# A change to a kernel

A Trainium2 kernel in raw Bass. Each change is traced through the code before it is run; then its result is given, and at the end why.

## The inputs

From the reference program:

~~~python
D_MODEL = 1024
BATCH = 1
SEQ = 256
DEPTH = 1
DEC_BATCH = 8
DEC_SEQ = 8
PAST_LEN = 1024
PAGE_SIZE = 128
HEAD_DIM = 64
NSA_HEADS = D_MODEL // 128
NSA_KV_GROUPS = 2
NSA_REP = NSA_HEADS // NSA_KV_GROUPS
CMP_BLOCK = 32
CMP_STRIDE = 16
CMP_HIDDEN = 2 * HEAD_DIM
SEL_BLOCK = 64
N_SEL = 16
WINDOW = 512
DIFF_HEADS = D_MODEL // 256
DIFF_DV = 2 * HEAD_DIM
ROT_DIM = HEAD_DIM // 4
ROPE_THETA = 500000.0
N_EXPERTS = 32
TOP_K = 4
D_FF = D_MODEL
SWIGLU_LIMIT = 7.0
SWIGLU_ALPHA = 1.702
RMS_EPS = 1e-5
Q_BLOCK = 128
SEL_Q_BLOCK = 32
EXPERT_BLOCK = 128
FORCE_BONUS = 1e4
SCALE = HEAD_DIM ** -0.5
Q_NSA_W = NSA_HEADS * HEAD_DIM
KV_NSA_W = 2 * NSA_KV_GROUPS * HEAD_DIM
GATE_NSA_W = 3 * NSA_HEADS
Q_DIFF_W = DIFF_HEADS * 2 * HEAD_DIM
V_DIFF_W = DIFF_HEADS * DIFF_DV
IN_COLS = Q_NSA_W + 3 * KV_NSA_W + GATE_NSA_W + 2 * Q_DIFF_W + V_DIFF_W + 2 * D_MODEL
kernel_name = 'nsa_diffattn_gated_moe_step'
~~~

The reference program's inputs, by name, type and shape:

~~~text
x_prompt: float32 [1, 256, 1024]
x_sample: float32 [8, 8, 1024]
cache_cmp_kv: float32 [1, 80, 128, 2, 2, 64]
cache_sel_kv: float32 [1, 80, 128, 2, 2, 64]
state_win_kv: float32 [1, 8, 512, 2, 2, 64]
cache_diff_k: float32 [1, 80, 128, 4, 2, 64]
cache_diff_v: float32 [1, 80, 128, 4, 128]
page_table: int32 [8, 8]
norm_mix: float32 [1, 1024]
w_in: float32 [1, 1024, 4888]
cmp_pe: float32 [1, 2, 32, 64]
w_cmp1: float32 [1, 2, 2048, 128]
w_cmp2: float32 [1, 2, 128, 64]
diff_lambda: float32 [1, 4, 64]
diff_subln: float32 [1, 128]
w_br_nsa: float32 [1, 512, 1024]
w_br_diff: float32 [1, 512, 1024]
w_out: float32 [1, 1024, 1024]
norm_ffn: float32 [1, 1024]
w_router: float32 [1, 1024, 32]
b_router: float32 [1, 32]
w_gate_up: float32 [1, 32, 1024, 2048]
b_gate_up: float32 [1, 32, 2048]
w_down: float32 [1, 32, 1024, 1024]
b_down: float32 [1, 32, 1024]
norm_final: float32 [1024]
~~~

## The kernel

This version passes the check below. Parts that the changes do not touch are left out, as marked.

~~~python
import numpy as np
import concourse.bass as bass
from concourse import mybir
from contextlib import ExitStack
F32 = mybir.dt.float32
BF16 = mybir.dt.bfloat16
I32 = mybir.dt.int32
U32 = mybir.dt.uint32
ALU = mybir.AluOpType
ACT = mybir.ActivationFunctionType
AX = mybir.AxisListType.X
D = 1024
KD = D // 128
SEQ = 256
NB, NT = 8, 8
NS = NB * NT
NTOK = SEQ + NS
ROWS = (128, 128, NS)
# ... lines 19 to 29 left out
NE, TOPK, DFF = 32, 4, 1024
# ... lines 31 to 36 left out
P_CMP, P_SEL, P_WIN, P_GN, P_KD, P_VD, PW = 0, 256, 512, 768, 792, 1304, 1816
BS = 64
NBLK_OVER = 20
NBLK = NE + NBLK_OVER
def shape_constants():
# ... lines 42 to 57 left out
    kb, kt = np.arange(NS) // NT, np.arange(NS) % NT
    t = p % NT
    nsa = np.full((128, NB // 2, NS), NEG)
    for i in range(NB // 2):
        b = 2 * i + p // 64
        nsa[:, i] = np.where((kb[None] == b[:, None]) & (kt[None] <= t[:, None]), 0, NEG)
    a["newn"] = nsa.reshape(128, -1)
    dif = np.full((128, NB, NS), NEG)
    for b in range(NB):
        dif[:, b] = np.where((kb[None] == b) & (kt[None] <= t[:, None]), 0, NEG)
    a["newd"] = dif.reshape(128, -1)
    a["oldw"] = np.where(np.arange(NT)[None] > t[:, None], 0, NEG)
    a["rsum"] = (p[:, None] // 32 == p[None] // 32) & (t[:, None] == t[None])
    row, col = p[:, None], p[None]
    own = (row // 32 == col // 32) & (col % 32 < NT)
    a["c0"] = own & (row % 32 == col % 32)
    a["c1"] = own & (row % 32 == col % 32 + NT)
    a["blk"] = np.tile(np.arange(1, PAST // SB - 1), (128, 1))
    a["phase"] = p[:, None] == (col % 16) * 8 + col // 16
    d = {}
    d["lower"] = row < col
    d["ones"] = np.ones((128, 128))
    d["before"] = np.where((row < col) & (row < NE), 1, 0)[:, :NE]
    d["expert"] = np.tile(np.arange(NE), (128, 1))
    d["over"] = np.tile(np.arange(NBLK_OVER), (128, 1))
    d["pairs"] = np.tile(2 * np.arange(NBLK_OVER // 2), (128, 1))
    d["pmod"] = (p % NE)[:, None]
    d["pair128"] = np.tile(2 * BS * np.arange(1, NBLK // 2), (128, 1))
    d["token"] = np.tile(np.arange(NTOK), (128, 1))
    d["pair"] = np.tile(np.arange(NBLK // 2), (128, 1))
    d["tokid"] = np.stack([p, 128 + p, SEQ + p], 1)
    out = []
    for group in (a, d):
        at, where = 0, {}
        for name, v in group.items():
            where[name] = (at, v.shape[1])
            at += v.shape[1]
        out += [np.ascontiguousarray(np.concatenate([np.asarray(v, f) for v in group.values()], 1)), where]
    return out
class Steps:
    def __init__(self, eng, own, primed=()):
        self.eng, self.default, self.base, self.last = eng, own, {}, None
        self.n = {s.name: 1 for s in primed}
    def __call__(self, ins, sem=None):
        sem = sem or self.default
        self.n[sem.name] = self.n.get(sem.name, 0) + 1
        ins.then_inc(sem, 1)
        self.last = (sem, self.n[sem.name])
# ... lines 106 to 114 stand in the diff
            got = self.n.get(s, 0) - self.start.get(s, 0)
            assert got == k, (s, got, k, {q: self.n[q] - self.start.get(q, 0) for q in self.n})
            self.n[s] = self.start.get(s, 0) + (trips * k if trips else 0)
        self.base, self.last = {}, None
def build(nc, io, const_a, at_a, const_b, at_b):
    ctx = ExitStack()
    with ctx:
        sem = lambda name: ctx.enter_context(nc.semaphore(name))
        arena = ctx.enter_context(nc.sbuf_tensor("arena", [128, 53200], F32))
        PS = ctx.enter_context(nc.psum_tensor("PS", [128, 8 * 512], F32))
        def at(off, *dims):
            n = int(np.prod(dims))
            v = arena[:, off:off + n]
            if len(dims) == 2:
                return v.rearrange("p (a b) -> p a b", b=dims[1])
            if len(dims) == 3:
                return v.rearrange("p (a b c) -> p a b c", b=dims[1], c=dims[2])
            if len(dims) == 4:
                return v.rearrange("p (a b c d) -> p a b c d", b=dims[1], c=dims[2], d=dims[3])
            return v
        def bank(k, n=512, off=0):
            return PS[:, 512 * k + off:512 * k + off + n]
        wslot = [at(4096 * s, KD, 512) for s in range(4)]
        sel_raw = at(0, 2, NPAGE, 256)
        win_raw = at(4096, 2, WIN // PAGE, 256)
        dv_raw = [[at(6144 + 512 * j, 512) for j in range(NPAGE)],
                  [at(34304 + 512 * j if j < NPAGE - 1 else 30720, 512) for j in range(NPAGE)]]
        w1 = at(10240, 2, CB // 2, 128)
        xin = at(18432, 3, D)
        hrows = at(18432, 3, 256)
        cmpT = at(18432, 4, 2, CS // 2, PAST // CS)
        kdT = at(18432, 4, PAST)
        xnT = at(22528, KD, NTOK)
        ropet = [at(25088 + 384 * k, 384) for k in range(4)]
        ebuf = at(22528, 2048)
        ptb = at(24576, 2048)
        qraw, qrot, qdif = (at(26624 + 1536 * k, 3, 512) for k in range(3))
        ons, ods = at(19456, 2, 512), at(20480, 2, 4, 128)
        pvt = at(21504, 512)
        cmp_raw = at(14336, NPAGE, 512)
        dk_raw = at(26624, NPAGE, 512)
        qTraw, qTrot, qTd = (at(31232 + 1024 * k, 4, SEQ) for k in range(3))
        winT, selT = at(31232, 2, WIN), at(32256, 2, PAST)
        proj = at(34304, 3, PW)
        onT, odT = at(39752, 4, NTOK), at(41032, 4, NTOK)
# ... lines 160 to 188 left out
        gate_dram = nc.dram_tensor("gate_scratch", [NS, 24], F32, kind="Internal").ap()
# ... lines 190 to 244 left out
        def pe_projection(pe, pairs, first, xnT=xnT):
            for n, (j0, j1) in enumerate(pairs):
                q = first + n
# ... lines 248 to 286 left out
        SELW, WINW = PAST + NS, WIN + NS
# ... lines 288 to 304 left out
        def sync_attention(sp, early):
# ... lines 306 to 308 left out
            def cmp_pages(i, first=False):
                for b in range(2):
                    for k in range(4):
                        for h in range(2):
                            pg = page_of(sp, i, b, 2 * k + h)
                            if h == 0 and not first:
# ... lines 315 to 318 left out
            def sel_win_pages(i, first=False):
                for b in range(2):
                    for k in range(2):
                        for h in range(4):
                            pg = page_of(sp, i, b, 4 * k + h)
                            if b + k + h == 0 and not first:
# ... lines 325 to 328 left out
            def dk_pages(i, b, first=False):
                for pg in range(NPAGE):
                    page = page_of(sp, i, b, pg)
                    if not first:
# ... lines 333 to 340 left out
            with sp.Fori(1, PAIRS_OF_SEQ) as i:
# ... lines 342 to 347 left out
        def pool_attention(pool, st):
            vd_d = io["cache_diff_v"][0].rearrange("n p h e -> n p (h e)")
            def values_in(i, b, first=False):
                for pg in range(NPAGE):
                    page = page_of(pool, i, b, pg)
                    if pg == 0 and not first:
                        past(pool, l_pv, i * 3 + (0 if b else -2))
                    pool.dma_start(dv_raw[b][pg], vd_d[bass.ds(page, 1)].rearrange("a p n -> (a p) n")).then_inc(dv_in[2 * b + pg // 4], 16)
            def queries_of(i, first=False):
                if not first:
# ... lines 358 to 368 left out
            with pool.Fori(1, PAIRS_OF_SEQ) as i:
# ... lines 370 to 373 left out
        def pe_attention(pe):
            out_done(pe, G_END - 1)
            with pe.Fori(0, PAIRS_OF_SEQ) as i:
                def tp(n, items, order=ident):
# ... lines 378 to 381 left out
                    for src, col in items:
# ... lines 383 to 402 left out
                def dif_values(b):
# ... lines 404 to 412 left out
                    for j in range(NPAGE + 1):
                        for h in range(4):
# ... lines 415 to 417 left out
                            else:
                                last = nc.tensor.matmul(out, ptl[0:NS, J_NEW, 32 * h:32 * h + 32], proj[0:NS, 2, P_VD + 128 * h:P_VD + 128 * h + 128], start=False, stop=True)
# ... lines 420 to 478 left out
                for br, n, j0 in ((1, NPAGE, 0), (2, WIN // PAGE, J_WIN), (0, 0, 0)):
                    raw = sel_raw if br == 1 else win_raw
                    for j in range(n + 1):
                        for b in range(2):
                            for g in range(2):
# ... lines 484 to 488 left out
                                elif br:
                                    base = (P_SEL if br == 1 else P_WIN) + 128 + 64 * g
                                    last = nc.tensor.matmul(out, ptl[0:NS, J_NEW + br - 1, r0:r0 + 32], proj[0:NS, 2, base:base + 64],
# ... lines 492 to 502 left out
        def l_evac(eng, st, i, n, which, copy):
# ... lines 504 to 531 left out
            elif n == G_P + 3:
                st(copy(ptl[0:NS, J_NEW:J_NEW + 2, :], s4[0:NS, 0:2]))
# ... lines 534 to 545 left out
            else:
# ... lines 547 to 551 left out
                else:
                    st(copy(ptl[0:NS, J_NEW, :], src[0:NS, 0:128]), l_out[which])
# ... lines 554 to 557 left out
        def act_attention(act, st):
            copy = lambda d, s: nc.scalar.activation(d, s, ACT.Copy)
            before, st = st, Steps(act, l_act, primed)
            with act.Fori(0, PAIRS_OF_SEQ) as i:
                st.enter(i, ACT_PER_TURN)
# ... lines 563 to 593 left out
        def dve_attention(dve, st):
# ... lines 595 to 597 left out
            with dve.Fori(0, PAIRS_OF_SEQ) as i:
                st.enter(i, DVE_PER_TURN)
# ... lines 600 to 605 left out
                def dif_mask(b):
                    past(dve, l_sc, i * 3 + 1 + 2 * b)
                    newd = const("newd", NB, NS)[:, bass.ds(2 * i + b, 1), :].rearrange("p a n -> p (a n)")
                    st(V.tensor_tensor(s_new, s_new, newd, ALU.add))
# ... lines 610 to 631 left out
                newn = const("newn", NB // 2, NS)[:, bass.ds(i, 1), :].rearrange("p a n -> p (a n)")
                st(V.tensor_tensor(s_new, s_new, newn, ALU.add))
                negmax(1, s_cmp)
                st(V.tensor_tensor(s_win[:, 0:NT], s_win[:, 0:NT], const("oldw"), ALU.add))
                st(V.tensor_tensor(s_win[:, WIN:WINW], s_win[:, WIN:WINW], newn, ALU.add))
# ... lines 637 to 647 left out
                st(V.tensor_tensor(mass, pgs[:, 4:4 + 4 * n14].rearrange("p (a b) -> p a b", b=4),
                                   pgs[:, 3:3 + 4 * n14].rearrange("p (a b) -> p a b", b=4), ALU.add))
# ... lines 650 to 661 left out
                st(V.tensor_tensor(mid, mid, dropm.unsqueeze(2).to_broadcast([128, n14, SB]), ALU.add))
# ... lines 663 to 678 left out
                st(V.scalar_tensor_tensor(osm[:, 0:64], pv_nsa[:, 1], lcf[:, 2:3], osm[:, 0:64], ALU.mult, ALU.add))
                st.own()
                st(V.scalar_tensor_tensor(osm[:, 0:64], pv_nsa[:, 2], lcf[:, 0:1], osm[:, 0:64], ALU.mult, ALU.add))
# ... lines 682 to 688 left out
                st(V.tensor_scalar(lvar, lsum[:, 5:7], 1.0 / 128, EPS, ALU.mult, ALU.add), l_var)
# ... lines 690 to 699 left out
        x5 = at(33280, 3, D)
# ... lines 701 to 707 left out
        g1, sg1, u1, av = (at(27648 + 512 * k, 512) for k in range(4))
# ... lines 709 to 756 left out
        pick_ready, pick_full, hg_ready = sem("pick_ready"), sem("pick_full"), sem("hg_ready")
# ... lines 758 to 760 left out
        e_used = sem("e_used")
        bias_row = [sem(f"bias_row{u}") for u in range(2)]
        x_tp, x_out, g_full, u_full, g1_ready, sg_ready, a_ready, a_tp, a_out, yb_full, y_ready = (
            sem(n) for n in ("x_tp", "x_out", "g_full", "u_full", "g1_ready", "sg_ready", "a_ready",
                             "a_tp", "a_out", "yb_full", "y_ready"))
        comb_full, comb_added, spread_ready = sem("comb_full"), sem("comb_added"), sem("spread_ready")
        sq8, var8, root8, out_ready, out_stored = (sem(n) for n in ("sq8", "var8", "root8", "out_ready", "out_stored"))
        dx, sum_ready = sem("dve_experts_own"), sem("sum_ready")
        primed += [x_tp, yb_full, a_out, a_ready, y_ready, spread_ready]
        comb = [PS[:, 6 * 512:8 * 512], PS[:, 2 * 512:6 * 512].rearrange("p (a n) -> p a n", n=1024)[:, :, 0:512]]
        V3 = [(t, nh) for t in range(3) for nh in range(2)]
        def m_out_done(eng, n):
            eng.wait_ge(m_out[0], n // 2 + 1)
            if n >= 1:
                eng.wait_ge(m_out[1], (n + 1) // 2)
        wgu = io["w_gate_up"][0].rearrange("e (p k) n -> e p k n", k=KD)
        wdn = io["w_down"][0].rearrange("e (h p k) n -> e p h k n", h=2, k=4)
        def block_weights(eng, e, s, u):
            role, j = s // 4, s % 4
            dst, arrival = wring[role][:, 2 * j:2 * j + 2, :], e_in[s]
            if role < 2:
                src = wgu[e, :, 2 * j:2 * j + 2, D * role:D * role + D]
            else:
                src = wdn[e, :, j // 2, 2 * (j % 2):2 * (j % 2) + 2, :]
                if u:
                    dst, arrival = wdown2[j], e2_in[j]
            if not isinstance(e, int):
                src = src.rearrange("a p k n -> (a p) k n")
            eng.dma_start(dst, src).then_inc(arrival, 16)
        GATE_UP, DOWN = range(8), range(8, 12)
        def sync_merge(sp):
            def gate_chunk(j):
                c0, w = CHUNKS[j]
                sp.dma_start(chunk_at(j), w_in[:, :, c0:c0 + w]).then_inc(w_arrived[CHUNK_SLOT[j]], 16)
            sp.wait_ge(l_hid, PAIRS_OF_SEQ)
            gate_chunk(6)
            gate_chunk(7)
            past(sp, l_pv, PAIRS_OF_SEQ * 3 - 1)
            gate_chunk(8)
            load(sp, "xn5", xnT5.rearrange("p k n -> p (k n)"), xn_dram)
            past(sp, l_sc, PAIRS_OF_SEQ * 3)
            gate_chunk(9)
            past(sp, l_tp, PAIRS_OF_SEQ * L_TP)
            past(sp, l_out[1], PAIRS_OF_SEQ * L_TP // 2)
            load(sp, "late", cstb, io["const_b"])
            load(sp, "late", gffn, io["norm_ffn"].rearrange("a (p k) -> p (a k)", k=KD))
            load(sp, "late", wr, io["w_router"][0].rearrange("(p k) e -> p k e", k=KD))
            load(sp, "late", rb, io["b_router"].to_broadcast([128, NE]))
            load(sp, "late", nfin, io["norm_final"].rearrange("(a n) -> a n", a=1).to_broadcast([128, D]))
            for s in range(3):
                load(sp, "bias", b32[32 * s:32 * s + 32, 0:2 * D], io["b_gate_up"][0])
                load(sp, "bias", b32[32 * s:32 * s + 32, 2 * D:3 * D], io["b_down"][0])
            sp.wait_ge(pj_full, 20)
            load(sp, "br", br_n, io["w_br_nsa"][0].rearrange("(k p) n -> p k n", p=128))
            load(sp, "br", br_d, io["w_br_diff"][0].rearrange("(k p) n -> p k n", p=128))
            sp.wait_ge(pj_full, 25)
            for t in range(3):
                load(sp, "late", x5[0:ROWS[t], t, :], x_rows[t])
            load(sp, "wout", w_out, io["w_out"][0].rearrange("(k p) n -> p k n", p=128))
            sp.wait_ge(br_full, 5)
            for s in GATE_UP:
                block_weights(sp, 0, s, 0)
            sp.wait_ge(z_full, 5)
            for s in DOWN:
                block_weights(sp, 0, s, 0)
            sp.wait_ge(bias_ready, 1)
            for s in DOWN:
                block_weights(sp, 1, s, 1)
            for s in GATE_UP:
                sp.wait_ge(e_used, s + 1)
                block_weights(sp, 1, s, 1)
            AFTER = (-16, -8, -12)
            def pair_weights(i, experts):
                for u in range(2):
                    for role in range(3):
# ... lines 836 to 842 stand in the diff
            with sp.If(more > 0):
                with sp.Fori(NE // 2, more + NE // 2) as i:
                    e2 = [sp.value_load(ebi[0:1, bass.ds(2 * i + u, 1)], min_val=0, max_val=NE - 1) for u in range(2)]
                    pair_weights(i, [bass.ds(e, 1) for e in e2])
            yp, ys = io["y_prompt"][0], io["y_sample"].rearrange("b t d -> (b t) d")
            for t in range(3):
                sp.wait_ge(out_ready, t + 1)
                sp.dma_start(yp[128 * t:128 * t + 128] if t < 2 else ys, x5[0:ROWS[t], t, :]).then_inc(out_stored, 16)
            sp.wait_ge(out_stored, 48)
        def pool_moe(pool, st):
            G = nc.gpsimd
            pool.wait_ge(l_odn, PAIRS_OF_SEQ)
            G.memset(pad, 0.0).then_inc(pool_clear, 1)
            def bias_rows(u, b):
                G.tensor_copy(bsel[u][0:96], b.to_broadcast([96, BS])).then_inc(bias_row[u], 1)
            pool.wait_ge(hot_ready, 1)
            for u in range(2):
                bias_rows(u, ohb[0:96, u:u + 1])
            pool.wait_ge(blocks_ready, 1)
            more = pool.value_load(novi[0:1, 0:1], min_val=0, max_val=NBLK_OVER // 2)
            with pool.Fori(0, more + NE // 2) as i:
                for u in range(2):
                    past(pool, yb_full, i * 2 + (u + 1))
                    bias_rows(u, ohb[0:96, bass.ds(2 * i + (u + 2), 1)])
        def pe_merge(pe):
            def tp(n, items):
                if n >= 2:
                    pe.wait_ge(m_out[n % 2], n // 2)
                for src, col in items:
                    r, c = src.shape[0], src.free_size()
                    last = nc.tensor.transpose(bank(n % 2)[0:c, col:col + r], src, ident[0:r, 0:r])
                last.then_inc(m_tp, 1)
            l_out_done(pe, PAIRS_OF_SEQ - 1, L_TP - 1)
            arrived(pe, "xn5")
            pe_projection(pe, PAIRS[3:5], 3, xnT5)
            arrived(pe, "br")
            arrived(pe, "br")
            for e in range(2):
                pe.wait_ge(pj_out[e], 15)
            for v in range(5):
                if v >= 3:
                    pe.wait_ge(m_done, v - 2)
                b = 2 + 2 * (v % 3)
                for src, w, bb in ((onT, br_n, b), (odT, br_d, b + 1)):
                    for k in range(4):
# ... lines 888 to 896 left out
            def out_proj(v):
                m_out_done(pe, 2 * (v // 2) + 1)
# ... lines 899 to 908 left out
            def logits(t):
                m_out_done(pe, 7 + 2 * t)
# ... lines 911 to 936 left out
            nc.tensor.matmul(bank(4)[:, 0:NE], nb[0:NE], dispatch_const("before")[0:NE], start=True, stop=True)
            nc.tensor.matmul(bank(4)[:, NE:NE + 1], nb[0:NE], dispatch_const("ones")[0:NE, 0:1], start=True, stop=True).then_inc(ov_full, 1)
            def spread_out(i, t):
# ... lines 940 to 942 left out
                else:
                    out = comb[t].rearrange("p (h n) -> p h n", h=2) if t == 0 else comb[t]
# ... lines 945 to 947 left out
            def picked(p):
                pe.wait_ge(pick_ready, p + 1)
                for t in range(3):
                    for h in range(2):
                        last = nc.tensor.matmul(bank(h), pick[0:ROWS[t], t], hn[t][0:ROWS[t], 512 * h:512 * h + 512], start=(t == 0), stop=(t == 2))
                last.then_inc(pick_full, 1)
            def rows_t(p):
                for k in range(KD):
                    if k % 4 == 0:
                        pe.wait_ge(hg_ready, p * 2 + (k // 4 + 1))
                    last = nc.tensor.transpose(bank(k // 4)[:, 128 * (k % 4):128 * (k % 4) + 128], hg[:, 128 * k:128 * k + 128], ident)
                last.then_inc(x_tp, 1)
            def slot_marks():
                pe.wait_ge(marks_ready, 1)
                for a in range(12):
                    r = ROWS[a // TOPK]
                    last = nc.tensor.matmul(bank(7)[:, 0:NBLK], at_slot[0:r, a], pair_tg[0:r, a].rearrange("p q c -> p (q c)"), start=(a == 0), stop=(a == 11))
                last.then_inc(m_tp, 1)
            def gate_or_up(i, u, role):
                b, full = 2 + 2 * role + u, (g_full, u_full)[role]
                if role == 0:
                    pe.wait_ge(bias_row[u], i + 1)
                for k in range(KD):
                    if k % 2 == 0:
                        pe.wait_ge(e_in[4 * role + k // 2], i * 32 + (e_base[4 * role + k // 2] + 16 * (u + 1)))
                    for h in range(2):
                        last = nc.tensor.matmul(bank(b)[64 * h:64 * h + 64], hTm[:, k, BS * u:BS * u + BS], wring[role][:, k, 512 * h:512 * h + 512],
                                                start=(k == 0), stop=False)
                    if k % 2:
                        last.then_inc(e_used, 1)
                for h in range(2):
                    last = nc.tensor.matmul(bank(b)[64 * h:64 * h + 64], bsel[u][0:96, 0:BS], bias16[0:96, D * role + 512 * h:D * role + 512 * h + 512],
                                            start=False, stop=True)
                last.then_inc(full, 1)
            def acts_t(i, u):
                past(pe, a_ready, i * 2 + (u + 1))
                for k in range(4):
                    last = nc.tensor.transpose(bank(1 + 2 * u)[:, 128 * k:128 * k + 128], av[:, k:512:4], ident)
                last.then_inc(a_tp, 1)
            def down(i, u):
                past(pe, a_out, i * 2 + (u + 1))
                for c in range(KD):
                    if c % 2 == 0:
                        pe.wait_ge(e2_in[c // 2] if u else e_in[8 + c // 2], i * 16 + (16 + (0 if u else e_base[8 + c // 2])))
                    for h in range(2):
                        last = nc.tensor.matmul(bank(6 + u)[64 * h:64 * h + 64], aT[u][:, c % 4, 64 * (c // 4):64 * (c // 4) + 64],
                                                (wdown2[c // 2][:, c % 2] if u else wring[2][:, c])[:, 512 * h:512 * h + 512], start=(c == 0), stop=False)
                    if c % 2:
                        last.then_inc(e_used, 1)
                for h in range(2):
                    last = nc.tensor.matmul(bank(6 + u)[64 * h:64 * h + 64], bsel[u][0:96, 0:BS], bias16[0:96, 2 * D + 512 * h:2 * D + 512 * h + 512],
                                            start=False, stop=True)
                last.then_inc(yb_full, 1)
            def combine_early(i):
                past(pe, y_ready, i * 2)
                past(pe, spread_ready, i)
                pe.wait_ge(hg_ready, i * 2 + 4)
                spread_out(i, 0)
# ... lines 1006 to 1012 stand in the diff
                picked(i + 1)
                gate_or_up(i, 1, 0)
                combine_early(i)
# ... lines 1016 to 1025 stand in the diff
                down(i, 1)
            def last_pair(i):
                gate_or_up(i, 0, 1)
                pe.wait_ge(x_out, i * 2 + 2)
                pe.wait_ge(pick_ready, i + 2)
                nc.tensor.matmul(bank(1)[:, 0:1], pick[:, 0], hn[0][:, 0:1], start=True, stop=True).then_inc(pick_full, 1)
                combine_early(i)
# ... lines 1033 to 1041 stand in the diff
                down(i, 1)
            picked(0)
            rows_t(0)
            pe.wait_ge(bias_ready, 1)
            pe.wait_ge(x_out, 1)
            gate_or_up(0, 0, 0)
            slot_marks()
# ... lines 1049 to 1060 stand in the diff
        def act_merge(act, st):
            A = nc.scalar.activation
            for q in (3, 4):
                for s in range(4):
                    j, t = PAIRS[q][s // 2], s % 2
                    act.wait_ge(pj_full, 5 * q + s + 1)
                    st(A(gsig[:, t, 512 * (j - 6):512 * (j - 6) + 512], bank(proj_bank(q, s)), ACT.Sigmoid), pj_out[t])
                act.wait_ge(pj_full, 5 * q + 5)
                for s in range(2):
                    j = PAIRS[q][s]
                    st(A(gsig[0:NS, 2, 512 * (j - 6):512 * (j - 6) + 512], bank(proj_bank(q, 4))[64 * s:64 * s + 64], ACT.Sigmoid), pj_out[s])
            def evac(n, gain):
                act.wait_ge(m_tp, n + 1)
                t, r = (n % 6) // 2, ROWS[(n % 6) // 2]
                for k in range(4 if gain else 1):
                    if gain:
                        st(A(hT6[:, k, 128 * t:128 * t + r], bank(0)[:, r * k:r * k + r], ACT.Copy, scale=gffn[:, k:k + 1]),
                           m_out[0] if k == 3 else None)
                    else:
                        st(A(mT[:, 0:4, 128 * t:128 * t + r], bank(0)[:, 0:4 * r].rearrange("p (k n) -> p k n", k=4), ACT.Copy), m_out[0])
            for n in (0, 2, 4):
                evac(n, False)
            arrived(act, "late")
            for t in range(3):
                r = ROWS[t]
                act.wait_ge(x2_done, 2 * t + 2)
                if t:
                    st.own()
                st(A(sq5[0:r], x5[0:r, t], ACT.Square, accum_out=ssf[0:r, t:t + 1]), sq_done)
                act.wait_ge(var5, t + 1)
                st(A(ssf[0:r, 3 + t:4 + t], ssf[0:r, 3 + t:4 + t], ACT.Sqrt), root5)
            for n in (6, 8, 10):
                evac(n, True)
            act.wait_ge(gt_in, 1)
            st(A(gt, gt, ACT.Exp), gt_exp)
            def picked_out(p):
                act.wait_ge(pick_full, p + 1)
                past(act, x_tp, p)
                for h in range(2):
                    A(hg[:, 512 * h:512 * h + 512], bank(h), ACT.Copy).then_inc(hg_ready, 1)
            picked_out(0)
            act.wait_ge(m_tp, 13)
            st(A(slot_tg.rearrange("p q c -> p (q c)"), bank(7)[:, 0:NBLK], ACT.Copy), m_out[0])
            act.wait_ge(blocks_ready, 1)
            more = act.value_load(novi[0:1, 0:1], min_val=0, max_val=NBLK_OVER // 2)
            with act.Fori(0, more + NE // 2) as i:
                for u in range(2):
                    act.wait_ge(g1_ready, i * 2 + (u + 1))
                    A(sg1, g1, ACT.Sigmoid, scale=ALPHA).then_inc(sg_ready, 1)
# ... lines 1110 to 1117 left out
            def square(t):
                r = ROWS[t]
                act.wait_ge(sum_ready, t + 1)
                st(A(sqf[t][0:r], x5[0:r, t], ACT.Square, accum_out=ssf[0:r, t:t + 1]), sq8)
# ... lines 1122 to 1128 left out
        def dve_merge(dve, st):
            V = nc.vector
            for v, (t, nh) in enumerate(V3):
# ... lines 1132 to 1141 left out
                st(V.tensor_tensor(gn, gn, gd, ALU.add), m_done)
# ... lines 1143 to 1160 left out
            for t in range(3):
                r = ROWS[t]
                for nh in range(2):
                    v, p = min(2 * t + nh, 4), 64 if 2 * t + nh == 5 else 0
                    dve.wait_ge(z_full, v + 1)
                    xv = x5[0:r, t, 512 * nh:512 * nh + 512]
                    st(V.tensor_tensor(xv, xv, bank(2 + v)[p:p + r], ALU.add), x2_done)
                dve.wait_ge(sq_done, t + 1)
                s = ssf[0:r, 3 + t:4 + t]
                st(V.tensor_scalar(s, ssf[0:r, t:t + 1], 1.0 / D, EPS, ALU.mult, ALU.add), var5)
# ... lines 1171 to 1173 left out
                st(V.tensor_scalar(hn[t][0:r].rearrange("p (k q) -> p k q", k=KD), x5[0:r, t].rearrange("p (q k) -> p k q", k=KD), s, None, ALU.mult), hn_ready)
# ... lines 1175 to 1196 left out
            st(V.tensor_tensor(lg[:, 0:2], bank(2)[:, 0:2 * NE].rearrange("p (t e) -> p t e", t=2), rb.unsqueeze(1).to_broadcast([128, 2, NE]), ALU.add))
            op(V.tensor_tensor, lg[0:NS, 2], bank(2)[0:NS, 2 * NE:3 * NE], rb[0:NS], ALU.add)
# ... lines 1199 to 1215 left out
            def steps_over(out, src, ge):
                cmp = ALU.is_ge if ge else ALU.is_gt
                op(V.tensor_scalar, out, src, float(BS), None, cmp)
                for c in range(2, NTOK // BS if NTOK % BS == 0 else NTOK // BS + 1):
                    op(V.scalar_tensor_tensor, out, src, float(BS * c), out, cmp, ALU.add)
# ... lines 1221 to 1229 left out
            op(V.tensor_tensor, qa, qq, ovb3, ALU.add)
            op(V.tensor_tensor, qa, qa, ex3, ALU.subtract)
            op(V.tensor_scalar, qb_, qq, 0.0, None, ALU.is_gt)
            op(V.scalar_tensor_tensor, qa, qa, float(NE - 1), qb_, ALU.add, ALU.mult)
            op(V.tensor_tensor, qa, qa, ex3, ALU.add)
            op(V.scalar_tensor_tensor, qb_, qq, -float(BS), rk3, ALU.mult, ALU.add)
            op(V.scalar_tensor_tensor, qa, qa, float(BS), qb_, ALU.mult, ALU.add)
# ... lines 1237 to 1239 left out
            iota, dflat = dispatch_const("token")[:, 0:2 * BS], dest.rearrange("p t k -> p (t k)")
            def pick_rows(st, dm):
                for k in range(TOPK):
                    for t in range(3):
                        d = dm[:, TOPK * t + k:TOPK * t + k + 1]
                        st(V.scalar_tensor_tensor(pick[:, t], iota, d, pick[:, t], ALU.is_equal, ALU.add) if k else
                           V.tensor_scalar(pick[:, t], iota, d, None, ALU.is_equal), pick_ready if (k, t) == (TOPK - 1, 2) else None)
                    if k < TOPK - 1:
                        st.own()
            pick_rows(st, dflat)
            pf, sf = pairn.unsqueeze(2), slotn.unsqueeze(2)
            op(V.tensor_tensor, pair_cmp, dflat.unsqueeze(2).to_broadcast([128, 12, NBLK // 2 - 1]),
               dispatch_const("pair128").unsqueeze(1).to_broadcast([128, 12, NBLK // 2 - 1]), ALU.is_ge)
            op(V.reduce_sum, pairn, pair_cmp, AX)
            op(V.scalar_tensor_tensor, slotn, pairn, -float(2 * BS), dflat, ALU.mult, ALU.add)
            st(V.tensor_tensor(at_slot, iota.unsqueeze(1).to_broadcast([128, 12, 2 * BS]), sf.to_broadcast([128, 12, 2 * BS]), ALU.is_equal))
            op(V.tensor_tensor, at_pair, dispatch_const("pair").unsqueeze(1).to_broadcast([128, 12, NBLK // 2]), pf.to_broadcast([128, 12, NBLK // 2]), ALU.is_equal)
            st(V.tensor_tensor(pair_tg[:, :, :, 1], at_pair, gt.rearrange("p t k -> p (t k)").unsqueeze(2).to_broadcast([128, 12, NBLK // 2]), ALU.mult))
            for t in range(3):
                st(V.tensor_scalar(pair_tg[:, TOPK * t:TOPK * t + TOPK, :, 0], at_pair[:, TOPK * t:TOPK * t + TOPK], dispatch_const("tokid")[:, t:t + 1], None, ALU.mult),
                   marks_ready if t == 2 else None)
            def rows_out(st, u):
                x = PS[:, 0:1024].rearrange("p (k n) -> p k n", k=KD)[:, :, BS * u:BS * u + BS]
                st(V.tensor_tensor(hTm[:, :, BS * u:BS * u + BS], x, gffn.unsqueeze(2).to_broadcast([128, KD, BS]), ALU.mult), x_out)
            def next_pick(st, p):
                st(V.tensor_scalar(from_pair, from_pair if p is not None else dflat, float(2 * BS), None, ALU.subtract))
                dve.wait_ge(pick_full, 1 if p is None else p)
                st.own()
                pick_rows(st, from_pair)
            next_pick(st, None)
            past(dve, x_tp, 1)
            for u in range(2):
                rows_out(st, u)
            op(V.tensor_tensor, nr, nr, ovb[:, 0:NE], ALU.add)
            op(V.tensor_tensor, etmp, nr.unsqueeze(1).to_broadcast([128, NBLK_OVER, NE]), dispatch_const("over").unsqueeze(2).to_broadcast([128, NBLK_OVER, NE]), ALU.is_le)
            op(V.reduce_sum, ebf[:, NE:NBLK], etmp, AX)
            op(V.tensor_scalar, ebf[:, NE:NBLK], ebf[:, NE:NBLK], float(NE - 1), None, ALU.min)
            st(V.tensor_copy(ebi, ebf))
            op(V.tensor_scalar, ohb[0:96, NE:NBLK], ebf[0:96, NE:NBLK], dispatch_const("pmod")[0:96], None, ALU.is_equal)
            op(V.tensor_scalar, etmp[:, 0, 0:NBLK_OVER // 2], dispatch_const("pairs"), ovb[:, NE:NE + 1], None, ALU.is_lt)
            op(V.reduce_sum, novp, etmp[:, 0, 0:NBLK_OVER // 2], AX)
            st(V.tensor_copy(novi, novp), blocks_ready)
            dve.wait_ge(blocks_ready, 1)
            more = dve.value_load(novi[0:1, 0:1], min_val=0, max_val=NBLK_OVER // 2)
            before, st = st, Steps(dve, dx, primed)
# ... lines 1285 to 1311 stand in the diff
                rows_out(st, 1)
                st(V.tensor_copy(cur_tg, slot_tg[:, bass.ds(i, 1), :].rearrange("p a c -> p (a c)")))
# ... lines 1314 to 1322 stand in the diff
            for h in range(2):
                v = x5[0:NS, 2, 512 * h:512 * h + 512]
                st(V.tensor_tensor(v, v, bank(0)[64 * h:64 * h + 64], ALU.add), sum_ready if h else None)
            def final_norm(t):
                r = ROWS[t]
                s = ssf[0:r, 3 + t:4 + t]
                dve.wait_ge(sq8, t + 1)
                st(V.tensor_scalar(s, ssf[0:r, t:t + 1], 1.0 / D, EPS, ALU.mult, ALU.add), var8)
                dve.wait_ge(root8, t + 1)
                st(V.reciprocal(s, s))
                st.own()
                st(V.scalar_tensor_tensor(x5[0:r, t], x5[0:r, t], s, nfin[0:r], ALU.mult, ALU.mult), out_ready)
            for t in range(3):
                final_norm(t)
        block = ctx.enter_context(nc.Block())
        @block.sync
        def _(sp):
            def store(dst, src):
                nonlocal n_stored
                n_stored += 16
                sp.dma_start(dst, src).then_inc(stored, 16)
            def load_chunk(j):
                c0, w, slot = *CHUNKS[j], CHUNK_SLOT[j]
                sp.dma_start(chunk_at(j)[:, :, 0:w], w_in[:, :, c0:c0 + w]).then_inc(w_arrived[slot], 16)
            for t in range(3):
                load(sp, f"x{t}", xin[0:ROWS[t], t, :], x_rows[t])
            load(sp, "const", cst, io["const_a"])
            load(sp, "const", gmix, io["norm_mix"].rearrange("a (k p) -> p (a k)", p=128),
                 allow_slow_non_contiguous=True)
            for j in range(4):
                load_chunk(j)
            load(sp, "small", peraw[0:CB, :], io["cmp_pe"].rearrange("a c (l q) d -> (a c l) (q d)", q=2))
            load(sp, "small", w2, io["w_cmp2"].rearrange("a c h d -> h (a c) d"))
            load(sp, "small", dl, io["diff_lambda"].rearrange("a m d -> a (m d)").to_broadcast([128, 256]))
            load(sp, "small", sg, io["diff_subln"].rearrange("a (p o) -> (a p) o", o=1))
            load(sp, "small", ptab[:, :], io["page_table"].rearrange("(a b) n -> a (b n)", a=1))
            sp.wait_ge(xn_ready, 6)
            out_done(sp, 5)
            sp.dma_start(xn_dram, xnT.rearrange("p k n -> p (k n)")).then_inc(xn_stored, 16)
            sp.wait_ge(pj_full, 5)
            load_chunk(4)
            load_chunk(5)
            sp.wait_ge(pj_full, 10)
            for c in range(2):
                load(sp, "w1", w1[:, c], io["w_cmp1"][0, c].rearrange("(l p) h -> p l h", p=128))
# ... lines 1368 to 1371 left out
            store(gate_dram, gates[0:NS, 2, :])
# ... lines 1373 to 1382 left out
            for name, p0, w in (("cmp_kv", P_CMP, 256), ("sel_kv", P_SEL, 256), ("diff_k", P_KD, 512), ("diff_v", P_VD, 512)):
# ... lines 1384 to 1387 left out
                store(sa.rearrange(fl), proj[0:NS, 2, p0:p0 + w])
# ... lines 1389 to 1411 left out
        def _(pe):
            def tp(n, items):
                if n >= 2:
                    pe.wait_ge(tp_out[n % 2], n // 2)
                for src, col in items:
# ... lines 1417 to 1463 left out
            def values(u):
# ... lines 1465 to 1470 left out
                for m in range(4):
                    for j in range(ng):
# ... lines 1473 to 1478 left out
                        else:
                            base = (P_SEL if kind == "sel" else P_WIN) + 128 + 64 * g
                            v = proj[:, j, base:base + 64]
# ... lines 1482 to 1672 left out
        def _(dve):
            st = Steps(dve, dve_own)
            V = nc.vector
            def rstd(dst, src, n):
                st(V.tensor_scalar(dst, src, 1.0 / n, EPS, ALU.mult, ALU.add), var_ready)
# ... lines 1678 to 1702 left out
            def rope(src, dst, nh):
# ... lines 1704 to 1711 left out
                st(V.tensor_tensor(dst[:, :, :, 8:16], tmp[2], tmp[3], ALU.add), roped)
# ... lines 1713 to 1741 left out
            st(V.scalar_tensor_tensor(cmat, const("c1"), lam[:, 4:5], const("c0"), ALU.mult, ALU.add), lam_done)
            def masked(u):
# ... lines 1744 to 1751 left out
                st(V.tensor_tensor(e, s, m.unsqueeze(1).to_broadcast([128, 4, nk]), ALU.add), s_read)
# ... lines 1753 to 1758 left out
            def combine(u):
# ... lines 1760 to 1773 left out
                if kind == "dif":
# ... lines 1775 to 1778 left out
                    st(V.tensor_tensor(ods[:, t, 2 * g:2 * g + 2, :], tm[:, 0:2], tm[:, 2:4], ALU.add))
                else:
# ... lines 1781 to 1784 left out
                    if kind != "sel":
                        st.own()
                        st(V.tensor_tensor(dst, dst, out, ALU.add))
# ... lines 1788 to 1843 left out
~~~

## The check

Each version is built for the chip and then run in the instruction-level simulator with its race detector on. The run must end, and the outputs must be finite and agree with the reference within bounds. A version can fail by a data race, a semaphore race, a deadlock, NaN or inf, wrong values, a read of memory that it has not written, or a refusal by the build. The simulator fills memory that was never written with NaN and refuses most reads of bytes that still belong to an earlier tile. The race detector takes semaphore waits and drains, with what follows from them, as order. Queue order serves between TensorE's matmuls and transposes, except in the row-tile case below; on another engine it does not order a compute instruction's write after an earlier compute instruction's read, whatever the distance. It also counts as data races, when nothing orders them, two engines on one PSUM bank and 32-partition quadrant, reads included; two matmuls from different row tiles of one tiling mode into one bank and quadrant; and two Pool instructions in which different Q7 cores both read or both write the same 16 partitions, the cores being counted from each operand's start partition. A wait on an engine's compute instruction covers its earlier compute instructions. Most reads of SBUF or PSUM bytes last written under another tensor's name are refused, padding included.

## Change 1, to the kernel above

~~~diff
--- before.py
+++ after.py
@@ -106,9 +106,9 @@
     def own(self):
         sem, n = self.last
         self.eng.wait_ge(sem, self.base.get(sem.name, 0) + n)
-    def enter(self, i, per):
+    def enter(self, i, per, first=0):
         self.start, self.per = dict(self.n), per
-        self.base = {s: i * k for s, k in per.items()}
+        self.base = {s: i * k - first * k if first else i * k for s, k in per.items()}
     def leave(self, trips):
         for s in set(self.n) | set(self.per):
             k = self.per.get(s, 0)
@@ -836,7 +836,12 @@
                         for j in range(4):
                             sp.wait_ge(e_used, i * 24 + (12 * u + AFTER[role] + j + 1))
                             block_weights(sp, experts[u], 4 * role + j, u)
-            with sp.Fori(1, NE // 2) as i:
+            for u in range(2):
+                for role, after in ((2, 8), (0, 12), (1, 16)) if u == 0 else ((0, 20), (1, 28), (2, 24)):
+                    for j in range(4):
+                        sp.wait_ge(e_used, after + j + 1)
+                        block_weights(sp, 2 + u, 4 * role + j, u)
+            with sp.Fori(2, NE // 2) as i:
                 pair_weights(i, [bass.ds(2 * i + u, 1) for u in range(2)])
             sp.wait_ge(blocks_ready, 1)
             more = sp.value_load(novi[0:1, 0:1], min_val=0, max_val=NBLK_OVER // 2)
@@ -1006,7 +1011,21 @@
                 spread_out(i, 2).then_inc(comb_full, 1)
             def combine_late(i):
                 spread_out(i, 1).then_inc(comb_full, 1)
-                pe.wait_ge(comb_added, i * 4 + 1)
+                pe.wait_ge(comb_added, i * 4 - 3)
+            def first_pair():
+                gate_or_up(0, 0, 1)
+                pe.wait_ge(x_out, 2)
+                picked(1)
+                pe.wait_ge(hg_ready, 4)
+                acts_t(0, 0)
+                down(0, 0)
+                rows_t(1)
+                gate_or_up(0, 1, 0)
+                gate_or_up(0, 1, 1)
+                pe.wait_ge(x_out, 3)
+                gate_or_up(1, 0, 0)
+                acts_t(0, 1)
+                down(0, 1)
             def pair(i):
                 gate_or_up(i, 0, 1)
                 pe.wait_ge(x_out, i * 2 + 2)
@@ -1016,10 +1035,10 @@
                 acts_t(i, 0)
                 combine_late(i)
                 down(i, 0)
-                pe.wait_ge(comb_added, i * 4 + 3)
+                pe.wait_ge(comb_added, i * 4 - 1)
                 rows_t(i + 1)
                 gate_or_up(i, 1, 1)
-                pe.wait_ge(comb_added, i * 4 + 4)
+                pe.wait_ge(comb_added, i * 4)
                 pe.wait_ge(x_out, i * 2 + 3)
                 gate_or_up(i + 1, 0, 0)
                 acts_t(i, 1)
@@ -1033,9 +1052,9 @@
                 acts_t(i, 0)
                 combine_late(i)
                 down(i, 0)
-                pe.wait_ge(comb_added, i * 4 + 3)
+                pe.wait_ge(comb_added, i * 4 - 1)
                 nc.tensor.transpose(bank(0)[:, 0:128], hg[:, 0:128], ident).then_inc(x_tp, 1)
-                pe.wait_ge(comb_added, i * 4 + 4)
+                pe.wait_ge(comb_added, i * 4)
                 gate_or_up(i, 1, 0)
                 gate_or_up(i, 1, 1)
                 acts_t(i, 1)
@@ -1049,12 +1068,13 @@
             m_out_done(pe, 12)
             pe.wait_ge(blocks_ready, 1)
             more = pe.value_load(novi[0:1, 0:1], min_val=0, max_val=NBLK_OVER // 2)
-            with pe.Fori(0, more + (NE // 2 - 1)) as i:
+            first_pair()
+            with pe.Fori(1, more + (NE // 2 - 1)) as i:
                 pair(i)
             last_pair(more + (NE // 2 - 1))
             past(pe, y_ready, (more + NE // 2) * 2)
             past(pe, spread_ready, more + NE // 2)
-            pe.wait_ge(comb_added, (more + NE // 2) * 4)
+            pe.wait_ge(comb_added, (more + (NE // 2 - 1)) * 4)
             for t in range(3):
                 last = spread_out(None, t)
             last.then_inc(comb_full, 1)
@@ -1285,27 +1305,15 @@
             def swiglu(i, u):
                 dve.wait_ge(g_full, i * 2 + (u + 1))
                 st(V.tensor_scalar(g1, bank(2 + u), LIM, None, ALU.min), g1_ready)
+                dve.wait_ge(sg_ready, i * 2 + (u + 1))
+                st(V.tensor_tensor(g1, g1, sg1, ALU.mult))
                 dve.wait_ge(u_full, i * 2 + (u + 1))
                 st(V.tensor_scalar(u1, bank(4 + u), -LIM, LIM, ALU.max, ALU.min))
-                st.own()
-                st(V.scalar_tensor_tensor(u1, u1, 1.0, g1, ALU.add, ALU.mult))
-                dve.wait_ge(sg_ready, i * 2 + (u + 1))
-                st.own()
                 if u:
                     dve.wait_ge(a_tp, i * 2 + 1)
-                st(V.tensor_tensor(av, u1, sg1, ALU.mult), a_ready)
-            m_out_done(dve, 12)
-            with dve.Fori(0, more + NE // 2) as i:
-                st.enter(i, {"dve_experts_own": 17, "x_out": 2, "g1_ready": 2, "a_ready": 2, "comb_added": 4, "spread_ready": 1, "pick_ready": 1})
-                swiglu(i, 0)
-                dve.wait_ge(comb_full, i * 2 + 1)
-                st(V.tensor_tensor(x5[:, 0], x5[:, 0], comb[0], ALU.add), comb_added)
-                for h in range(2):
-                    v = x5[0:NS, 2, 512 * h:512 * h + 512]
-                    st(V.tensor_tensor(v, v, bank(0)[64 * h:64 * h + 64], ALU.add), comb_added)
-                dve.wait_ge(comb_full, i * 2 + 2)
-                v = x5[:, 1].rearrange("p (h n) -> p h n", h=2)
-                st(V.tensor_tensor(v, v, comb[1], ALU.add), comb_added)
+                st.own()
+                st(V.scalar_tensor_tensor(av, u1, 1.0, g1, ALU.add, ALU.mult), a_ready)
+            def second_half(i):
                 past(dve, x_tp, i + 2)
                 rows_out(st, 0)
                 swiglu(i, 1)
@@ -1314,9 +1322,24 @@
                 st.own()
                 st(V.tensor_scalar(spread, dispatch_const("token"), cur_tg[:, 0:1], cur_tg[:, 1:2], ALU.is_equal, ALU.mult), spread_ready)
                 next_pick(st, i + 2)
+            m_out_done(dve, 12)
+            swiglu(0, 0)
+            second_half(0)
+            with dve.Fori(1, more + NE // 2) as i:
+                st.enter(i, {"dve_experts_own": 17, "x_out": 2, "g1_ready": 2, "a_ready": 2, "comb_added": 4, "spread_ready": 1, "pick_ready": 1}, 1)
+                swiglu(i, 0)
+                dve.wait_ge(comb_full, i * 2 - 1)
+                st(V.tensor_tensor(x5[:, 0], x5[:, 0], comb[0], ALU.add), comb_added)
+                for h in range(2):
+                    v = x5[0:NS, 2, 512 * h:512 * h + 512]
+                    st(V.tensor_tensor(v, v, bank(0)[64 * h:64 * h + 64], ALU.add), comb_added)
+                dve.wait_ge(comb_full, i * 2)
+                v = x5[:, 1].rearrange("p (h n) -> p h n", h=2)
+                st(V.tensor_tensor(v, v, comb[1], ALU.add), comb_added)
+                second_half(i)
             st.leave(None)
             st = before
-            dve.wait_ge(comb_full, (more + NE // 2) * 2 + 1)
+            dve.wait_ge(comb_full, (more + (NE // 2 - 1)) * 2 + 1)
             for t in range(2):
                 v = x5[:, t] if t == 0 else x5[:, t].rearrange("p (h n) -> p h n", h=2)
                 st(V.tensor_tensor(v, v, comb[t], ALU.add), sum_ready)
~~~

### Trace

**Step 1. Hunks, in order.**
- `Steps.enter`: new argument `first`; each base becomes `i*k - first*k`.
- `sync_merge`: experts 2 and 3 are loaded by unrolled code with literal `e_used` waits; `Fori` starts at 2.
- `combine_late`: the `comb_added` wait drops by 4. `first_pair` is new, without any combine and with `gate_or_up(0,1,0)` after `rows_t(1)`.
- `pair`, `last_pair`: `comb_added` waits drop by 4.
- PE driver: `first_pair()`, `Fori(1, …)`, final `comb_added` of `(more+15)*4`.
- `swiglu`: `g1` is multiplied in place by `sg1`, then `av = (u1+1)*g1`.
- DVE driver: trip 0 is peeled without the adds; `comb_full` waits drop by 2; the tail is split out as `second_half`.

**Step 2. Does the Steps accounting hold?** `own` waits for `base + n`. After the peeled trip `n` already holds that trip's increments, and at i=1 the base is 17−17=0, so the waits continue the same count; at i=2 the base is 17. The `leave` assertion needs 17 own increments per trip: each swiglu has two (`g1*sg1` and the clamp), so 4, then `cur_tg` 1, `from_pair` 1, and `pick_rows` 12−1=11. The total is 17. `comb_added` has 1+2+1=4, `x_out` 2, `pick_ready` 1. All match.

**Step 3. Does the weight ring free the right slots?** Each gate, up or down pass increments `e_used` four times. The new PE order gives gu(0,0,0) 1–4, gu(0,0,1) 5–8, down(0,0) 9–12, gu(0,1,0) 13–16, gu(0,1,1) 17–20, gu(1,0,0) 21–24, down(0,1) 25–28. Then pair(1) has gu(1,0,1) at 29–32, gu(1,1,0) at 33–36, down(1,0) at 37–40.

For expert 2 the literals are down after 8, gate after 12, up after 16: they wait for 9–12, 13–16 and 17–20, which are exactly the last readers. For expert 3 they are gate after 20 (gu(1,0,0)), up after 28 (gu(1,0,1)), down after 24 (down(0,1), the last reader of `wdown2`). With the old AFTER value at i=1, role 0 would wait only for 9–12, now a down pass; the unrolled code avoids that. At i=2, u=0, role 0: 48−16+1=33, which is gu(1,1,0). The steady order has resumed.

**Step 4. Can SP and PE block each other?** SP issues expert 1's gate and up after e_used 1–8, then waits for down(0,0). That pass needs only expert 0's down weights, already sent. gu(1,0,0) needs expert 2's gate, released by 13–16. SP at "up after 28" needs gu(1,0,1), which needs expert 2's up (sent) and nothing later in the SP queue. down(0,1) needs expert 1's `wdown2`, sent at the start. No cycle. Every reload of a shared `e_in` semaphore follows an `e_used` whose matmul waited for the previous arrival, so no two loads in flight fill one count.

**Step 5. Is the PSUM reuse in `first_pair` ordered?**
- picked(1), banks 0 and 1: `wait_ge(x_out, 2)` covers `rows_out`'s reads.
- acts_t(0,0), bank 1: `wait_ge(hg_ready, 4)` covers ACT's copy.
- down(0,0), bank 6: there is no combine to wait for; the old out-projection reads of bank 6 by DVE precede the awaited `pick_ready`.
- rows_t(1), banks 0 and 1: ACT's read of bank 0 is under `hg_ready` 4, and of bank 1 under `past(pe, a_out, 1)` in down.
- gu(0,1,0) bank 3 and gu(0,1,1) bank 5: earlier DVE readers are covered as for bank 6.
- gu(1,0,0), bank 2: DVE's `g1` read is before the `a_ready` that acts_t(0,0) awaited.
- acts_t(0,1), bank 3: `a_ready` 2 covers the clamp's read of bank 3.
- down(0,1), bank 7: ACT's `slot_tg` copy is covered by `m_out_done(pe, 12)`.

**Step 6. Do the combine counts agree?** PE issues two `comb_full` per pair from i=1, so pair(1) produces 1 and 2; DVE waits for `i*2-1`=1 and `i*2`=2. DVE then raises `comb_added` to 1, 3, 4; PE waits for 1 before down(1,0) (bank 6), 3 before `rows_t` (bank 0), 4 before gu(2,0,0) (bank 2). At a middle trip i=8, PE waits for 29, 31, 32, while seven earlier trips made 28. With more=0, last_pair(15) waits for 57, 59 and 60, and the closing wait is 15*4=60. DVE's final `comb_full` is 31, after fifteen pairs gave 30. Pair(1) wants y_ready past 2 and spread_ready past 1, both from pair 0.

**Step 7. Is the in-place `g1` safe?** ACT reads `g1` for the sigmoid; the DVE overwrite follows `sg_ready`. The same wait orders the multiply after the clamp that wrote `g1`, since ACT waited for `g1_ready`. Before `av`, `st.own()` waits for the `u1` clamp, and that covers the earlier multiply. The product (u+1)·(g·sig) equals the old one apart from rounding order.

DVE program order does not order the next write of `g1` after `av`'s read. For u=1 in pair i, gu(i,1,0) precedes acts_t(i,0), so `g_full` proves nothing. But DVE first waits for `comb_full` i*2, raised by `combine_late` after acts_t(i,0), which waited for `a_ready`. In the first pair `past(dve, x_tp, 2)` comes from rows_t(1), also after acts_t. From u=1 to the next u=0, the `st.own()` after the `cur_tg` copy covers `av`. `u1` follows the same chain. For `sg1`, ACT's next write follows a later `g1_ready`, which covers the multiply.

**Step 8. `av` overwritten while PE transposes it?** For u=1 there is `dve.wait_ge(a_tp, i*2+1)`. For u=0 of trip i+1, the `u_full` wait precedes `av`; gu(i+1,0,1) is issued after acts_t(i,1), and a wait on a PE instruction covers earlier ones.

**Step 9. Other engines against the reordered first pair.** `rows_out(st,0)` writes the lower half of `hTm` after x_tp, behind gu(0,0,*). `rows_out(st,1)` follows `u_full` 2, behind both u=1 passes. In pair 0 `spread` is written only after `swiglu(0,1)`, and nothing reads it in pair 0. Pool refills `bsel[0]` after yb_full for down(0,0), which precedes gu(1,0,0)'s wait for `bias_row[0]` 2. `next_pick(st, 2)` waits for `pick_full` 2, after picked(1). `bass.ds(0,1)` in the peeled `cur_tg` copy is a constant slice.

ACT's loop still begins at 0. Its lines 1110 to 1117 are left out, so whether ACT waits on `comb_full` cannot be read. `last_pair` already has this order, with gu(i,1,0) after down and the `hg` transpose, so ACT's visible sequence tolerates it.

**Step 10. Weighing.** No printed line gives a fault. The removed trip-0 combine takes its waits with it consistently on PE and DVE. The riskiest new access is the in-place write of `g1` and its rewrite for the next half; `sg_ready` closes the first, and `comb_full` or `x_tp` closes the second. What remains is the hidden ACT lines. The forecast is a pass.

Verdict before the run: it passes the check (chance of passing: 85 in 100).

### Result

The version passed the check. It also gave the right result on a Trainium2 chip.

## Why change 1 passed

A near version failed with a data race:

~~~text
RaceCondition: Single-core race (core 0)
WRITE(arena) without proper synchronization with prior op WRITE(arena) that updates place_in0 to 544, but this WRITE only waited on place_in0 >= 528. Both are SDMA packets (numbered per (queue, engine) ring, over the whole run, in the order their producers registered them): prior is packets on HWDGE queue of SP (qSPDynamicHW) engines 0,1,2,3,4,5,6,7,8,9,10,11,12,13,14,15 (#416 on engine 0); current is packets on HWDGE queue of SP (qSPDynamicHW) engines 0,1,2,3,4,5,6,7,8,9,10,11,12,13,14,15 (#424 on engine 0): same ring (engine 0), but no packet from #416 up to (not including) #424 carries DMB  [cut]
[cut]
~~~

From that version to this one:

~~~diff
--- before.py
+++ after.py
@@ -837,5 +837,10 @@
                             sp.wait_ge(e_used, i * 24 + (12 * u + AFTER[role] + j + 1))
                             block_weights(sp, experts[u], 4 * role + j, u)
-            with sp.Fori(1, NE // 2) as i:
+            for u in range(2):
+                for role, after in ((2, 8), (0, 12), (1, 16)) if u == 0 else ((0, 20), (1, 28), (2, 24)):
+                    for j in range(4):
+                        sp.wait_ge(e_used, after + j + 1)
+                        block_weights(sp, 2 + u, 4 * role + j, u)
+            with sp.Fori(2, NE // 2) as i:
                 pair_weights(i, [bass.ds(2 * i + u, 1) for u in range(2)])
             sp.wait_ge(blocks_ready, 1)
~~~

The change swaps two passes of pair 0. In `first_pair`, `down(0, 0)` now raises `e_used` to 9–12, and `gate_or_up(0, 1, 0)`, the last reader of expert 1's gate weights, raises it to 13–16. SP may overwrite those chunks with expert 2's gate only after 13–16.

The unrolled `(0, 12)` with `sp.wait_ge(e_used, after + j + 1)` waits for exactly that. The loop formula at i=1, u=0, role 0 gives 24−16+j+1, that is 9–12.

The near version kept `sp.Fori(1, NE // 2)` and so waited for the down pass. Then nothing shows that expert 1's gate chunk has landed when expert 2's is issued over it. The message says this: two SP writes to `arena`, the prior one taking `place_in0` to 544, the later one ordered only after 528. Likely `place_in0` is `e_in[0]`, with 528 the arrival that `gate_or_up(0, 0, 0)` awaits and 544 the one `gate_or_up(0, 1, 0)` awaits.

In the kernel before the change, `gate_or_up(0, 1, 0)` held 9–12, so the same formula was right. The deciding rule is the Trainium skill's: one queue does not order two DMAs' writes, and the full count of its completion semaphore shows that a write has landed.

The trace in hindsight. The forecast was right. Step 3 decided it: it recounted `e_used` pass by pass and said that the old AFTER value at i=1 "would wait only for 9–12, now a down pass". That is the near version's fault. Recounted, the other old values at i=1 still follow the proper readers, so only role 0 of u=0 breaks. Step 5's read of bank 1 under `a_out` and step 9's view of ACT rest on left-out ACT lines; step 9 says so and argues from `last_pair`. The pass settles that doubt for the simulated run, and the chip gave the right result.

To carry over. When passes that increment one counting semaphore are reordered in a peeled iteration, recount which pass reaches each waited value. A refill waiting on the old number may follow the wrong reader, and queue order does not protect the overwritten load.
